# A change to a kernel

A Trainium2 kernel in raw Bass. Each change is traced through the code before it is run; then its result is given, and at the end why.

## The inputs

From the reference program:

~~~python
D_MODEL = 1024
BATCH = 1
SEQ = 1024
DEPTH = 2
GRID_W = 64
CTX_LEN = 256
CONV_WIDTH = 3
D_CONV = 512
N_DIFF_HEADS = 4
DIFF_QK_DIM = 64
DIFF_V_DIM = 128
D_ATTN = N_DIFF_HEADS * DIFF_V_DIM
N_FOURIER_GROUPS = 8
FOURIER_GROUP = D_MODEL // N_FOURIER_GROUPS
D_FF = 4 * D_MODEL
Q_BLOCK = 128
ROPE_BASE = 10000.0
LN_EPS = 1e-6
SUBLN_EPS = 1e-5
DEEPNORM_ALPHA = (2.0 * DEPTH) ** 0.25
DEEPNORM_BETA = (8.0 * DEPTH) ** -0.25
N_EVEN = (DEPTH + 1) // 2
N_ODD = DEPTH // 2
COL_CONV = 3 * D_CONV
COL_Q = N_DIFF_HEADS * 2 * DIFF_QK_DIM
COL_K = N_DIFF_HEADS * 2 * DIFF_QK_DIM
COL_V = D_ATTN
Q0 = COL_CONV
K0 = Q0 + COL_Q
V0 = K0 + COL_K
D_IN = V0 + COL_V
DEPTH_2 = 1
N_META = 16
D_MIX = D_MODEL
D_POOL = D_MIX // 4
POOL_WINDOWS = (2, 4, 8, 16)
POOL_GROUPS = len(POOL_WINDOWS)
POOL_GW = D_POOL // POOL_GROUPS
D_CONV_2 = D_MIX // 4
CONV_K = 31
D_RNN = D_MIX - D_POOL - D_CONV_2
RG_HEADS = 8
RG_HD = D_RNN // RG_HEADS
RG_CONV_K = 4
RG_C = 8.0
D_FF_2 = 4 * D_MODEL
def setup_inputs(seed=0):
    out = dict(first_inputs(seed))
    for name, value in second_inputs(seed + 1).items():
        if name != "x":
            out[name + "_2"] = value
    return out
def setup_inputs(seed=0):
    import zlib
    import numpy as np
    out = dict(_drawn_inputs(seed))
    spreads = {}
    factors = {'ctx': 4.651,
     'ada_b': 4.2,
     'lambda_qk': 8.0,
     'subln_g': 8.0,
     'convb_dw_b_2': 6.079,
     'convb_ln_g_2': 3.813,
     'convb_ln_b_2': 8.0,
     'rg_b_a_2': 31.682,
     'rg_b_x_2': 8.0,
     'pool_scale_2': 3.05}
    for name, (base, spread) in spreads.items():
        noise = np.random.default_rng([zlib.crc32(name.encode()), seed]).standard_normal(out[name].shape)
        drawn = base * np.exp(spread * noise) if base else spread * noise
        out[name] = __import__('jax').numpy.asarray(drawn.astype(out[name].dtype))
    for name, factor in factors.items():
        out[name] = (out[name] * factor).astype(out[name].dtype)
    return out
~~~

## The kernel

This version passes the check below. Parts that the changes do not touch are left out, as marked.

~~~python
import math
from contextlib import ExitStack
import numpy as np
import concourse.bass as bass
from concourse import mybir
P = 128
F32 = mybir.dt.float32
F32R = mybir.dt.float32r
ALU = mybir.AluOpType
ACT = mybir.ActivationFunctionType
AX_X = mybir.AxisListType.X
T = 1024
# ... lines 13 to 15 left out
CH = 512
NCH = T // CH
TPC = CH // P
CTX = 256
# ... lines 20 to 39 left out
N_SPLIT = 5
# ... lines 41 to 47 left out
    start, at, groups = {}, 0, []
# ... lines 49 to 60 left out
        self.sem, self.step, self.of = sem, step, of
        self.count, self.value = 0, {}
    def inc(self, *key):
        self.count += self.step
        if key and key in self.value and self.value[key] != self.count:
            raise ValueError(f"{self.sem} {key} is signalled twice or in another order")
        self.value[key] = self.count
        return self.sem, self.step
    def also(self, *key):
        self.value[key] = self.count
    def at(self, *key):
        if key not in self.value and not self.of.counting:
            raise KeyError(f"{self.sem} {key}")
        return self.sem, self.value.get(key, 0)
    def now(self):
        return self.sem, self.count
class Waits:
    def __init__(self, engine):
        self.engine, self.seen = engine, {}
    def wait_ge(self, sem, value):
        if value > self.seen.get(id(sem), 0):
            self.seen[id(sem)] = value
            self.engine.wait_ge(sem, value)
class Ring:
# ... lines 85 to 89 left out
    def take(self, on, key, *free, slot=None):
        if slot is None:
            slot = self.n % self.size
            self.n = slot + 1
        for signal, of in self.free[slot]:
            on.wait_ge(*signal.at(*of))
        self.free[slot] = free
        self.where[key] = slot
        return slot
    def of(self, *key):
        return self.where.get(key, 0)
# ... lines 101 to 106 left out
    def __init__(self, pieces, after=None, gate=None, zero=False, size=UNIT, ada=None, att=None):
        self.pieces, self.after, self.gate, self.zero = pieces, after, gate, zero
        self.size, self.ada, self.att = size, ada, att
        self.spot, self.before, self.left_by = None, [], ()
class Kernel:
# ... lines 112 to 123 left out
    def flag(self, name, step=1):
# ... lines 125 to 129 left out
    def place(self, name, at, shape, dtype=F32):
        return self.nc.alloc_sbuf_tensor_at(name, shape, dtype, offset=self.base + at)
    def allocate(self):
        self.base = (self.nc.sbuf_base + 31) // 32 * 32
        self.col_at, self.col_groups, n_cols = vector_columns()
        at = 0
# ... lines 136 to 141 left out
        self.ident = sb("ident", [P, P])
# ... lines 143 to 148 left out
        self.small = sb("small", [P, N_SMALL, 16])
# ... lines 150 to 157 left out
        self.temp = [sb(f"temp{i}", [P, CH]) for i in range(5)]
# ... lines 159 to 194 left out
        self.O = [place(f"O{i}", u_at + (8 + 16 * i) * KB, [P, TPC, HEADS * P]) for i in range(NCH)]
# ... lines 196 to 229 left out
        self.psum = self.stack.enter_context(self.nc.psum_tensor("psum", [P, 8, CH], F32))
# ... lines 231 to 237 left out
        self.banks, self.act_temp, self.stages, self.smalls = Ring(8), Ring(3), Ring(4), Ring(N_SMALL)
# ... lines 239 to 242 left out
        self.gate_turned, self.pe_done, self.ada_taken = s("gate_turned"), s("pe_done"), s("ada_taken")
        self.cc_ok, self.rooted, self.hat_ok = s("cc_ok"), s("rooted"), s("hat_ok")
        self.taken, self.hi = s("taken"), s("hi")
# ... lines 246 to 250 left out
        self.step, self.measured, self.scaled = s("dve_step"), s("measured"), s("scaled")
        self.ada_x_ok, self.mod_ok, self.lo, self.gated_ok = s("ada_x_ok"), s("mod_ok"), s("lo"), s("gated_ok")
        self.h_added, self.gate_spread = s("h_added"), s("gate_spread")
        self.dve_done, self.zeroed, self.dve_hat = s("dve_done"), s("zeroed"), s("dve_hat")
# ... lines 255 to 270 left out
        at = self.col_at[name] + i
        return self.cols[:, at:at + n]
    def bank(self, *key):
# ... lines 274 to 314 left out
        both = lambda what, h: [(what, h, c) for c in range(NCH)]
# ... lines 316 to 385 left out
        self.first, at = {}, 0
# ... lines 387 to 395 left out
    def place_units(self):
# ... lines 397 to 427 left out
        for u in self.split[:mix]:
# ... lines 429 to 439 left out
            else:
                slot = u.s % N_SPLIT
# ... lines 442 to 462 left out
        u.before = [("product", (name, blk - 1), "6")] if blk and (what, j) == ("u", 1) else left[hi] + (left[lo] if early else [])
# ... lines 464 to 467 left out
        u.hi, u.lo = (self.page_r[:, page].rearrange("p a n -> p (a n)") for page in (hi, lo))
# ... lines 469 to 489 left out
def sync_program(k, sp):
    on = Waits(sp)
    a, at = k.a, 0
    for g, used in enumerate(k.col_groups):
        sp.dma_start(k.temp[g][0:used, 0:P], a["vectors"][at:at + used, :]).then_inc(*k.vec_in[g].inc())
# ... lines 495 to 510 left out
def act_hi(k, act, on, hi, src, *key):
    return act.copy(hi, src).then_inc(*k.hi.inc(*key))
def dve_lo(k, dve, on, lo, src, hi, *key):
    on.wait_ge(*k.hi.at(*key))
    return dve.tensor_tensor(lo, src, hi.bitcast(F32), ALU.subtract).then_inc(*k.lo.inc(*key))
# ... lines 516 to 537 left out
    before = {4: 0, 5: 1, 6: 4, 7: 6}
# ... lines 539 to 545 left out
def dve_ada(k, dve, on, u, acc):
    layer, part, i = u.ada
# ... lines 548 to 551 left out
        if (layer, part) in ((0, 4), (0, 5)):
# ... lines 553 to 560 left out
    else:
        on.wait_ge(*k.ada_x_ok.at(layer, part, i - 1))
        dve.scalar_tensor_tensor(acc, u.raw, c, acc, ALU.mult, ALU.add).then_inc(*k.ada_x_ok.inc(layer, part, i))
# ... lines 564 to 570 left out
def dve_mod(k, dve, on, layer, part, conds=1):
# ... lines 572 to 580 left out
def pe_gate_row(k, pe, on, layer, which):
    banks = [k.banks.take(on, ("gate", layer, which, i), (k.gate_ok, (layer, which))) for i in range(2)]
    for i in range(KT):
        on.wait_ge(*k.gate_spread.at(layer, which, i))
        s = slice((i % 4) * P, (i % 4 + 1) * P)
        pe.matmul(k.psum[:, banks[i // 4], s], k.temp[3 + i // 4][:, s], k.ident[:], start=True, stop=True).then_inc(
# ... lines 587 to 624 left out
def dve_scale(k, dve, on, rows, rms, *key):
# ... lines 626 to 632 left out
    m.then_inc(*k.scaled.inc(*key))
# ... lines 634 to 636 left out
def pe_start(k, pe, on):
    on.wait_ge(*k.ident_ok.at())
    for g, used in enumerate(k.col_groups):
        on.wait_ge(*k.vec_in[g].at())
        b = k.banks.take(on, ("vec", g), (k.cols_ok, (g,)))
        pe.transpose(k.psum[:, b, 0:used], k.temp[g][0:used, 0:P], k.ident[0:used, 0:used]).then_inc(*k.vec_turned.inc(g))
    on.wait_ge(*k.cc_ok.at())
    for n, part in enumerate((1, 0)):
        banks = [k.banks.take(on, ("ada row", part, half), (k.ada_row_ok, (part, half))) for half in range(2)]
# ... lines 646 to 661 left out
def pool_start(k, pool, on):
    pool.memset(k.ident[:], 0.0).then_inc(*k.pool_step.inc())
# ... lines 664 to 672 left out
def act_start(k, act, on):
# ... lines 674 to 679 left out
    def hat(t):
        src, dst, _ = token_tile(k, t)
        act_root(k, act, on, P, "x", t)
        scale, bias = scale_bias(k, P, False, "x", t)
        on.wait_ge(*k.scaled.at("x", t))
# ... lines 685 to 698 left out
def dve_start(k, dve, on):
# ... lines 700 to 703 left out
    at = 0
    for g, used in enumerate(k.col_groups):
        on.wait_ge(*k.vec_turned.at(g))
        dve.tensor_copy(k.cols[:, at:at + used], k.bank("vec", g)[:, 0:used]).then_inc(*k.cols_ok.inc(g))
# ... lines 708 to 714 left out
    dve.tensor_reduce(k.lam[:, 0:2], pairs, AX_X, ALU.add).then_inc(*k.lam_ok.inc("sums"))
# ... lines 716 to 718 left out
    dve.tensor_scalar(k.lam[:, 4:5], k.lam[:, 4:5], -LAM_INIT, None, ALU.add).then_inc(*k.lam_ok.inc())
# ... lines 720 to 724 left out
    def mod(part):
        on.wait_ge(*k.ada_taken.at(0, part, KT - 1))
        for half in range(2):
            dve.tensor_copy(k.ada_rows[0:2, part, half * CH:(half + 1) * CH],
                            k.bank("ada row", part, half)[0:2, :]).then_inc(*k.ada_row_ok.inc(part, half))
# ... lines 730 to 745 left out
def act_turn_chunk(k, act, on, stage, c, scale, shift, u_free):
    u_free()
    for i in range(KT):
# ... lines 749 to 751 left out
        act.activation(v[:], k.bank("turn", stage, c, i), ACT.Identity, bias=shift(i), scale=scale(i)).then_inc(
# ... lines 753 to 755 left out
def dve_turn_chunk(k, dve, on, stage, c, between=None):
# ... lines 757 to 825 left out
        for part in range(3):
# ... lines 827 to 836 left out
def act_project(k, act, on):
# ... lines 838 to 846 left out
    scale, shift = (lambda i: k.mod[:, 0, 8 + i:9 + i]), (lambda i: k.mod[:, 0, i:i + 1])
    nothing = lambda: None
# ... lines 849 to 862 left out
    for h in range(HEADS):
# ... lines 864 to 867 left out
        act.copy(k.stage[n][:, 0:CTX], k.bank("kc", h)[:, 0:CTX]).then_inc(*k.taken.inc("kc", h))
        act_weights(k, act, on, 9 + h)
    for t in range(TT + CTT):
        on.wait_ge(*k.up_done.at("v", t))
        n = take_stage(k, on, "v", t)
        act.copy(k.stage[n][:], k.bank("v", t)).then_inc(*k.taken.inc("v", t))
# ... lines 874 to 877 left out
    for i in range(4):
        for part in range(3):
            m = 3 * i + part
            if part == 0:
                for c in range(NCH):
# ... lines 883 to 885 left out
                    act.copy(k.conv_gc[:, c * CH:(c + 1) * CH], k.bank("up", "project", ("conv", m), c)).then_inc(
# ... lines 887 to 892 left out
def dve_project(k, dve, on):
    for j in range(KT):
        v = k.temp[k.act_temp.of("ctx", j)]
        dve_lo(k, dve, on, k.Uc_lo[:, j, :], v[:, 0:CTX], k.Uc_hi[:, j, :], "uc", j)
    swap = [(i + 16) % 32 for i in range(32)]
    sw, xcos = k.temp[3], k.temp[4]
    def rope(what, h, c):
# ... lines 900 to 910 left out
        dve.tensor_tensor(st[:], sw[:], xcos[:], ALU.add).then_inc(*k.dve_done.inc(what, h, c))
# ... lines 912 to 931 left out
    for i in range(4):
        cv = k.cv[i % 2]
        for part in range(3):
            m = 3 * i + part
            for c in range(NCH):
                s = slice(c * CH, (c + 1) * CH)
                x = k.bank("up", "project", ("conv", m), c)
# ... lines 939 to 943 left out
                elif part == 2:
# ... lines 945 to 947 left out
            if part == 1:
# ... lines 949 to 952 left out
                for tap in (1, 2):
                    on.wait_ge(*k.step.now())
                    dve.scalar_tensor_tensor(cv[:], k.gv[:, tap:tap + T], w[tap], cv[:], ALU.mult, ALU.add).then_inc(
# ... lines 956 to 962 left out
def pool_project(k, pool, on):
# ... lines 964 to 974 left out
    for h in range(HEADS):
        for c in range(NCH):
            store(k.d_k[h, :, c * CH:(c + 1) * CH], k.stage[k.stages.of("k", h, c)][:], k.dve_done, "k", h, c)
        store(k.d_kc[h], k.stage[k.stages.of("kc", h)][:, 0:CTX], k.taken, "kc", h)
    for t in range(TT + CTT):
        store(k.d_v[t * P:(t + 1) * P, :], k.stage[k.stages.of("v", t)][:], k.taken, "v", t)
    for m in range(12):
        for key in ATT_IN_PROJECT.get(m, ()):
            low_att_unit(k, pool, on, k.att[key])
        if m % 3 == 2:
            for c in range(NCH):
                key = ("conv", m // 3, c)
                on.wait_ge(*k.dve_done.at("conv", m, c))
# ... lines 988 to 996 stand in the diff
    what, h, i = u.att
    KK, V = k.KK[h % 2], k.V[h % 2]
    on.wait_ge(*k.landed(u))
    k.wait_left(on, u.before)
    if what == "q":
        if h == 0:
            on.wait_ge(*k.up_done.at("v", TT + CTT - 1))
        last = act.copy(k.Q_hi[:, :, i * CH:(i + 1) * CH], u.raw[:].rearrange("p (c n) -> p c n", c=2))
    elif what == "k":
        last = act.copy(KK[:, i, 0:T], u.raw[:])
    elif what == "x":
        act.copy(KK[:, :, T:KEYS], u.raw[:, 0:2 * CTX].rearrange("p (c n) -> p c n", c=2))
        last = act.copy(V[:, 0, T:KEYS], u.raw[:, 2 * CTX:3 * CTX])
# ... lines 1010 to 1012 left out
def low_att_unit(k, engine, on, u):
    what, h, i = u.att
    KK, V = k.KK[h % 2], k.V[h % 2]
    low = slice(64, P)
# ... lines 1017 to 1023 left out
    elif what == "k":
        last = engine.tensor_tensor(KK[low, i, 0:T], u.raw[low, :], KK[low, i, 0:T].bitcast(F32), ALU.subtract)
    elif what == "x":
        engine.tensor_tensor(KK[low, :, T:KEYS], u.raw[low, 0:2 * CTX].rearrange("p (c n) -> p c n", c=2),
                             KK[low, :, T:KEYS].bitcast(F32), ALU.subtract).then_inc(*k.pool_step.inc())
        on.wait_ge(*k.pool_step.now())
        last = engine.tensor_tensor(V[:, 1, T:KEYS], u.raw[:, 2 * CTX:3 * CTX], V[:, 0, T:KEYS].bitcast(F32),
# ... lines 1031 to 1034 left out
SCORE_PARTS = ((0, CH), (CH, CH), (T, CTX))
def pe_scores(k, pe, on, i, c):
    h, qt = STEPS[i]
    s = slice(qt * P, (qt + 1) * P)
    for part, (first, n) in enumerate(SCORE_PARTS):
        k.banks.take(on, ("scores", i, c, part), (k.exp_done, (c, i)), slot=3 * c + part)
        out, keys = k.psum[:, 3 * c + part, 0:n], k.KK[h % 2][:, c, first:first + n]
        pe.matmul(out, k.Q_hi[:, c, s], keys, start=True, stop=False)
# ... lines 1043 to 1053 stand in the diff
        if i < len(STEPS):
            h, qt = STEPS[i]
            if qt == 0:
                for key in (("q", h, 0), ("k", h, 0), ("k", h, 1), ("x", h, 0)):
                    on.wait_ge(*k.att_lo.at("w", k.att[key].s))
            elif qt == TPC:
                on.wait_ge(*k.att_lo.at("w", k.att["q", h, 1].s))
            pe_scores(k, pe, on, i, 0)
        if i >= 2:
# ... lines 1063 to 1068 stand in the diff
            for c in range(2):
# ... lines 1070 to 1076 stand in the diff
            both = k.psum[:, O_BANK, 0:2 * P].rearrange("p (a n) -> p a n", a=2)
            for j in range(KEYS // P):
                on.wait_ge(*k.lo.at("PT", i - 2, j // 4))
                v = k.V[h % 2][:, :, j * P:(j + 1) * P]
                pe.matmul(both, k.PT_hi[:, j, :], v, start=j == 0, stop=False)
                m = pe.matmul(both, k.PT_lo[:, j, :], v, start=False, stop=j == KEYS // P - 1)
            m.then_inc(*k.pe_done.inc("O", i - 2))
            for what in ("x", "v"):
                k.freed[k.att[what, h, 0].s] = k.pe_done, ("O", i - 2)
    k.banks.n = 0
def units_at_step(i):
    h, qt = i // TT + 1, i % TT
    if qt == 0 and 1 <= i // TT < HEADS:
# ... lines 1090 to 1092 left out
    return {1: [("k", h, 0)], 2: [("k", h, 1)], 3: [("x", h, 0)], 4: [("v", h, 0)], 5: [("q", h, 0)]}.get(qt, [])
WEIGHTS_AT_STEP = {27: (0, 1), 32: (2,), 33: (3, 4)}
def act_attention(k, act, on):
    on.wait_ge(*k.up_done.at("project", ("conv", 11), 1))
    on.wait_ge(*k.dve_done.at("conv", 11, 1))
    def turned(i, part):
        if i:
            on.wait_ge(*k.pe_done.at("O", i - 1))
# ... lines 1101 to 1107 stand in the diff
        if c == 0:
            dst = k.prob0[i % 3]
            if i >= 3:
                on.wait_ge(*k.pe_done.at("PT", i - 3, 2))
        else:
            dst = k.prob1[i % 2]
            if i >= 2:
# ... lines 1115 to 1117 left out
    for i in range(len(STEPS) + 2):
        if 0 <= i - 1 < len(STEPS):
            p1 = k.prob1[(i - 1) % 2]
            on.wait_ge(*k.scaled.at("coefficient", i - 1))
            act.activation(p1[:], p1[:], ACT.Copy, scale=k.small[:, k.smalls.of("softmax", i - 1), 6:7]).then_inc(
                *k.act_done.inc("p1", i - 1))
        if i >= 2:
            turned(i - 2, 0)
            turned(i - 2, 1)
        if i < len(STEPS):
            exponential(i, 0)
        if i >= 2:
            turned(i - 2, 2)
        if i < len(STEPS):
# ... lines 1132 to 1141 stand in the diff
            act_hi(k, act, on, k.U_hi[:, c, j, :], k.conv_in[:, j, c * CH:(c + 1) * CH], "u", "conv", c, j)
        for key in units_at_step(i):
            act_att_unit(k, act, on, k.att[key])
        for n in WEIGHTS_AT_STEP.get(i, ()):
            act_weights(k, act, on, k.first["mix"] + n)
def dve_attention(k, dve, on):
    on.wait_ge(*k.up_done.at("project", ("conv", 11), 1))
    def maximum(c, i):
        n = k.smalls.of("softmax", i) if c else k.smalls.take(on, ("softmax", i))
        sm = k.small[:, n, :]
        on.wait_ge(*k.pe_done.at("scores", c, i))
        dve.tensor_reduce(sm[:, c:c + 1], score_columns(k, c), AX_X, ALU.max, negate=True).then_inc(
            *k.measured.inc("max", c, i))
# ... lines 1155 to 1161 stand in the diff
            maximum(0, i)
        if i >= 2:
            turned(i - 2, 0)
            turned(i - 2, 1)
        if now:
            maximum(1, i)
        if i >= 2:
# ... lines 1169 to 1179 stand in the diff
            on.wait_ge(*k.exp_done.at(1, i))
            on.wait_ge(*k.lam_ok.at())
            dve.reciprocal(sm[:, 4:6], sm[:, 2:4]).then_inc(*k.scaled.inc("sum", i))
            on.wait_ge(*k.scaled.at("sum", i))
            dve.scalar_tensor_tensor(sm[:, 6:7], sm[:, 5:6], sm[:, 2:3], k.lam[:, 4:5], ALU.mult,
                                     ALU.mult).then_inc(*k.scaled.inc("coefficient", i))
        if i >= 2 and STEPS[i - 2][0] == HEADS - 1:
            qt = STEPS[i - 2][1]
            sq, o = k.temp[3], k.O[qt // TPC][:, qt % TPC, :]
            on.wait_ge(*k.dve_done.at("O", i - 2))
            dve.tensor_tensor(sq[:], o, o, ALU.mult).then_inc(*k.step.inc())
            on.wait_ge(*k.step.now())
            dve.tensor_reduce(k.sumsq[:, qt, :], sq[:].rearrange("p (h d) -> p h d", h=HEADS), AX_X, ALU.add).then_inc(
                *k.dve_done.inc("sumsq", qt))
        if 4 <= i < 12:
            j, c = (i - 4) // 2, (i - 4) % 2
            dve_lo(k, dve, on, k.U_lo[:, c, j, :], k.conv_in[:, j, c * CH:(c + 1) * CH], k.U_hi[:, c, j, :], "u",
# ... lines 1197 to 1199 left out
def pool_attention(k, pool, on):
# ... lines 1201 to 1205 left out
    for i in range(len(STEPS) + 1):
        if i:
            p0, p1 = k.prob0[(i - 1) % 3], k.prob1[(i - 1) % 2]
            on.wait_ge(*k.att_lo.now())
            on.wait_ge(*k.act_done.at("p1", i - 1))
            pool.tensor_tensor(p0[:], p0[:], p1[:], ALU.add).then_inc(*k.pool_done.inc("mix", i - 1))
# ... lines 1212 to 1214 left out
    on.wait_ge(*k.pe_done.at("O", len(STEPS) - 1))
    for t in range(TT):
        pool.dma_start(k.H[:, t, :], x[:, t, :]).then_inc(*k.h_pool[t].inc("again"))
def u_operands(k, first, j, tt):
    s = slice((tt % TPC) * P, (tt % TPC + 1) * P)
    return k.U_hi[:, tt // TPC, first + j, s], k.U_lo[:, tt // TPC, first + j, s]
# ... lines 1221 to 1223 left out
def pe_down_tile(k, pe, on, stage, tt, units, operands, ready):
    banks = [k.banks.take(on, ("down", stage, tt, half), (k.h_added, (stage, tt, half))) for half in range(2)]
    for j, u in enumerate(units):
# ... lines 1227 to 1229 left out
        for half in range(2):
            s = slice(half * CH, (half + 1) * CH)
            m = three_passes(pe, k.psum[:, banks[half], :], l_hi, l_lo, u.hi[:, s], u.lo[:, s], j == 0, j == FB - 1)
# ... lines 1233 to 1237 left out
def dve_down_tile(k, dve, on, stage, tt, alpha, ready):
    for half in range(2):
# ... lines 1240 to 1242 left out
        acc = k.bank("down", stage, tt, half)
        if alpha == 1.0:
            m = dve.tensor_tensor(h, h, acc, ALU.add)
        else:
            m = dve.scalar_tensor_tensor(h, h, alpha, acc, ALU.mult, ALU.add)
        m.then_inc(*k.h_added.inc(stage, tt, half))
def pe_mix_out(k, pe, on):
    units = [k.unit("mix", j) for j in range(KT)]
    def heads(n):
        c, h = n // HEADS, n % HEADS
        b = k.banks.take(on, ("heads", n), (k.taken, ("heads", n)))
        on.wait_ge(*k.dve_done.at("O normed", c * TPC + TPC - 1))
        for t in range(TPC):
            m = pe.transpose(k.psum[:, b, t * P:(t + 1) * P], k.O[c][:, t, h * P:(h + 1) * P], k.ident[:])
# ... lines 1257 to 1264 left out
    for tt in range(TT):
        pe_down_tile(k, pe, on, "mix1", tt, units[FB:], lambda j, tt: u_operands(k, 4, j, tt),
                     lambda j, tt: on.wait_ge(*k.lo.at("u", "heads", tt // TPC, j)))
        pe_boundary(k, pe, on, BOUNDARY[0], tt)
def act_mix_out(k, act, on):
# ... lines 1270 to 1273 left out
    for n in range(2 * HEADS):
        c, h = n // HEADS, n % HEADS
        t = k.act_temp.take(on, ("heads", n), (k.lo, ("u", "heads", c, h)))
        on.wait_ge(*k.turned.at("heads", n))
        act.activation(k.temp[t][:], k.bank("heads", n), ACT.Copy, scale=k.softplus[:, 7, 0:1]).then_inc(
            *k.taken.inc("heads", n))
        on.wait_ge(*k.taken.at("heads", n))
        act_hi(k, act, on, k.U_hi[:, c, 4 + h, :], k.temp[t][:], "u", "heads", c, h)
# ... lines 1282 to 1286 left out
def dve_mix_out(k, dve, on):
# ... lines 1288 to 1293 left out
    for t in range(TT):
        o = k.O[t // TPC][:, t % TPC, :].rearrange("p (h d) -> p h d", h=HEADS)
        dve.tensor_tensor(o, o, k.sumsq[:, t, :].unsqueeze(2).to_broadcast([P, HEADS, P]), ALU.mult).then_inc(
            *k.dve_done.inc("O normed", t))
    ready = lambda tt: on.wait_ge(*k.h_pool[tt].at("again"))
    for tt in range(TT):
        if tt in (3, 5):
            on.wait_ge(*k.turned.at("heads", 2 * tt - 3))
            for n in range(2 * tt - 6, 2 * tt - 2):
                c, h = n // HEADS, n % HEADS
                dve_lo(k, dve, on, k.U_lo[:, c, 4 + h, :], k.temp[k.act_temp.of("heads", n)][:], k.U_hi[:, c, 4 + h, :],
# ... lines 1305 to 1314 left out
class Boundary:
    def __init__(self, name, down, rows, rms, scale, shift, from_u, fourier=False):
        self.name, self.down, self.rows, self.rms = name, down, rows, rms
        self.scale, self.shift, self.from_u, self.fourier = scale, shift, from_u, fourier
# ... lines 1319 to 1334 left out
    def place_free(self, k, on, tt):
# ... lines 1336 to 1341 left out
        elif self.name == "post2":
            on.wait_ge(*k.pe_done.at("even", KT - 1))
        else:
            on.wait_ge(*k.lo.at("u", "y", NCH - 1, KT - 1))
    def u_free(self, k, on, c):
        if self.from_u:
            on.wait_ge(*k.down_done.at(self.down, TPC - 1 if c == 0 else TT - 1, 1))
# ... lines 1349 to 1368 left out
def pe_boundary(k, pe, on, b, tt):
    if tt == TT - 2 and not b.fourier:
        pe_turn_chunk(k, pe, on, b.name, 0, [b.place(k, t) for t in range(TPC)], lambda t: on.wait_ge(*b.hat(k, t)))
def pe_boundary_rest(k, pe, on, b):
    pe_turn_chunk(k, pe, on, b.name, 1, [b.place(k, t) for t in range(TPC, TT)], lambda t: on.wait_ge(*b.hat(k, t)))
def act_boundary(k, act, on, b, tt):
    def hat(t):
        if not b.on_vector(t):
            b.place_free(k, on, t)
            scale, bias = scale_bias(k, P, b.rms, b.name, "pre", t)
            on.wait_ge(*k.scaled.at(b.name, "pre", t))
            act.activation(b.place(k, t), k.H[:, t, :], ACT.Identity, bias=bias, scale=scale).then_inc(
                *k.hat_ok.inc(b.name, t))
    def turn(n):
# ... lines 1383 to 1387 left out
        if 0 <= new < TT - 2:
            h = k.H[:, new, :]
            scale, bias = scale_bias(k, P, False, b.name, "post", new)
            on.wait_ge(*k.scaled.at(b.name, "post", new))
# ... lines 1392 to 1427 left out
def dve_boundary(k, dve, on, b, tt):
    def gain(t):
        h = k.H[:, t, :]
        mean, scale = k.small[:, k.smalls.of(b.name, "post", t), 12:13], scale_bias(k, P, True, b.name, "post", t)[0]
        on.wait_ge(*k.scaled.at(b.name, "post", t))
# ... lines 1433 to 1436 left out
        dve.scalar_tensor_tensor(h, h, scale, k.row_b[:], ALU.mult, ALU.add).then_inc(*k.dve_gained.inc(b.name, t))
# ... lines 1438 to 1445 left out
    def hat(t):
        if b.held_back(t) and b.on_vector(t):
            s, bias = scale_bias(k, P, b.rms, b.name, "pre", t)
            b.place_free(k, on, t)
            on.wait_ge(*k.scaled.at(b.name, "pre", t))
            dve.tensor_scalar(b.place(k, t), k.H[:, t, :], s, bias, ALU.mult, ALU.add).then_inc(*k.dve_hat.inc(b.name, t))
# ... lines 1452 to 1505 left out
def pool_boundary(k, pool, on, b):
    for t in range(TT - 2):
# ... lines 1508 to 1513 left out
        pool.tensor_tensor(h, h, k.row_b[:], ALU.add).then_inc(*k.pool_gained.inc(b.name, t))
# ... lines 1515 to 1519 left out
CHAIN = ("1", "6", "5", "3")
# ... lines 1521 to 1547 left out
    at = k.first[name] + 2 * FB * (blk + 1) + j
    return at if at < len(k.split) else None
def pe_mlp(k, pe, on, name, before, after):
    for blk in range(BLOCKS):
# ... lines 1552 to 1566 left out
        for tt in range(TT):
            pe_down_tile(k, pe, on, stage, tt, downs, lambda j, tt: a_operands(k, j, tt),
                         lambda j, tt: on.wait_ge(*k.lo.at("a", stage, j, tt // TPC)))
# ... lines 1570 to 1581 left out
def pe_products(k, pe, on, stage):
    at = k.banks.n
    for p in PRODUCTS:
# ... lines 1585 to 1587 left out
        for t in range(TPC):
            s = slice(t * P, (t + 1) * P)
            b = k.banks.take(on, ("product", stage, p, t), (k.h_added, (stage, p, t)),
                             slot=(at + t + (0 if p in CHAIN else TPC)) % 8)
# ... lines 1592 to 1595 left out
    k.banks.n = (at + TPC) % 8
# ... lines 1597 to 1607 left out
    hi, src = (weight_part(k, p, 0), weight_sum(k, p)) if weights else (act_part(k, p, 0), act_sum(k, p))
# ... lines 1609 to 1653 left out
    at = ADA_LANDS[e]
# ... lines 1655 to 1668 left out
def act_mlp(k, act, on, name, before, after):
    for blk in range(BLOCKS):
        stage = (name, blk)
        last = blk == BLOCKS - 1
        for q, (i, c) in enumerate(up_order(blk)):
# ... lines 1674 to 1678 left out
            act.activation(k.temp[t][:], k.bank("up", stage, i, c), ACT.Relu).then_inc(*k.relu_done.inc(stage, i, c))
            square = k.act_page[:, FB + i if last else i, c]
            on.wait_ge(*k.relu_done.at(stage, i, c))
            act.activation(square, k.temp[t][:], ACT.Square).then_inc(*k.squared.inc(stage, i, c))
# ... lines 1683 to 1708 left out
def dve_fold(k, dve, on, stage, j):
# ... lines 1710 to 1713 left out
    dve.tensor_tensor(total, a[:, j, 1], a[:, j + 2, 1], ALU.add).then_inc(*k.folded.inc(stage, "5", j))
# ... lines 1715 to 1740 left out
def dve_mlp(k, dve, on, name, before, alpha, after):
    for blk in range(BLOCKS):
# ... lines 1743 to 1765 left out
        if not last:
            if blk:
                ready = lambda tt: on.wait_ge(*k.h_added.at((name, blk - 1), "3", TPC - 1))
# ... lines 1769 to 1783 left out
        ready = lambda tt: on.wait_ge(*k.h_added.at((name, blk - 1), "3", TPC - 1))
# ... lines 1785 to 1836 left out
def dve_odd_fold(k, dve, on, t):
# ... lines 1838 to 1845 left out
    temp = k.fold_temp[t % 2]
    dve.tensor_tensor(temp[:], k.XF[:, t, :], k.XF[:, t + ODD_TILES, :], ALU.subtract).then_inc(
        *k.dve_done.inc("odd fold", t))
    if t == ODD_TILES - 1:
        on.wait_ge(*k.dve_done.at("odd fold", t))
        dve.tensor_tensor(k.XF[:, t, :], k.XF[:, t, :], k.XF[:, t + ODD_TILES, :], ALU.add).then_inc(
            *k.dve_done.inc("sum", t))
    dve_lo(k, dve, on, odd_fold(k, 1, t), groups(temp[:]), odd_fold(k, 0, t), "fold", t)
def pool_folds(k, pool, on):
    x = [k.XF[:, t, :] for t in range(TT)]
    for t in range(ODD_TILES - 1):
        on.wait_ge(*k.dve_done.at("odd fold", t))
        pool.tensor_tensor(x[t], x[t], x[t + ODD_TILES], ALU.add).then_inc(*k.pool_done.inc("sum", t))
    on.wait_ge(*k.pool_done.at("sum", 2))
    pool.tensor_tensor(x[4], x[0], x[2], ALU.subtract).then_inc(*k.pool_done.inc("even fold", 1, 0))
    pool.tensor_tensor(x[5], x[0], x[2], ALU.add).then_inc(*k.pool_done.inc("even fold", 0, 0))
    for which, src in ((1, x[4]), (0, x[5])):
        on.wait_ge(*k.hi.at("even fold", which, 0))
        on.wait_ge(*k.pool_done.at("even fold", which, 0))
        pool.tensor_tensor(even_fold(k, 1, 2 * which), groups(src), even_fold(k, 0, 2 * which).bitcast(F32),
                           ALU.subtract).then_inc(*k.pool_done.inc("even low", which))
def pe_fourier(k, pe, on):
    tables = [k.unit("table", i) for i in range(4)]
    banks = []
    for t in range(ODD_TILES):
# ... lines 1871 to 1873 left out
        at = t % 2 * CH
        for g in range(KT):
# ... lines 1876 to 1879 left out
            if t == ODD_TILES - 1:
                m.then_inc(*k.pe_done.inc("odd", g))
    for u in tables[0:2]:
        k.freed[u.s] = k.pe_done, ("odd", KT - 1)
    def evens(g):
        u = tables[2]
        on.wait_ge(*k.lo.at("w", u.s))
        on.wait_ge(*k.pool_done.at("even low", 0))
# ... lines 1888 to 1895 left out
        m.then_inc(*k.pe_done.inc("even", g))
    def channels(g):
# ... lines 1898 to 1901 left out
        for half in range(2):
# ... lines 1903 to 1912 left out
            if half:
                m.then_inc(*k.pe_done.inc("y1", g))
# ... lines 1915 to 1946 left out
def act_fourier(k, act, on):
# ... lines 1948 to 1952 left out
    def odds(g):
        on.wait_ge(*k.pe_done.at("odd", g))
        if g == 0:
            on.wait_ge(*k.lo.at("even fold", 0, 1))
            on.wait_ge(*k.pool_done.at("even low", 0))
        act.activation(k.odd_hi[:, g], k.bank("odd", g).rearrange("p (a n) -> p a n", a=2), ACT.Copy,
                       scale=k.mod[:, 1, 8 + g:9 + g]).then_inc(*k.hi.inc("odd", g))
    def evens(g):
        on.wait_ge(*k.pe_done.at("even", g))
        if g >= 2:
            on.wait_ge(*k.pe_done.at("y1", g - 2))
        for n, (src, dst) in enumerate(even_parts(k, 0, g)):
            act.activation(dst, src, ACT.Copy, scale=k.mod[:, 1, 8 + g:9 + g]).then_inc(*k.hi.inc("even", g, n))
    def channels(g):
        on.wait_ge(*k.pe_done.at("y1", g))
# ... lines 1968 to 1972 left out
    at = k.first["fout"]
# ... lines 1974 to 1989 left out
def dve_fourier(k, dve, on):
    x = [k.XF[:, t, :] for t in range(TT)]
    on.wait_ge(*k.pool_done.at("sum", 2))
    on.wait_ge(*k.dve_done.at("sum", 3))
    dve.tensor_tensor(x[6], x[1], x[3], ALU.subtract).then_inc(*k.dve_done.inc("even fold", 1, 1))
    dve.tensor_tensor(x[7], x[1], x[3], ALU.add).then_inc(*k.dve_done.inc("even fold", 0, 1))
# ... lines 1996 to 2010 left out
    def evens(g):
        scale = k.mod[:, 1, 8 + g:9 + g]
        on.wait_ge(*k.hi.at("even", g, 1))
        ends, first = k.bank("even", g)[:, 256::P], k.first_sum[:, g, :]
        e_hi, e_lo = k.even_hi[g % 2], k.even_lo[g % 2]
        dve.scalar_tensor_tensor(first, ends, scale, k.shift_sum[:, g, :], ALU.mult, ALU.add).then_inc(*k.step.inc())
# ... lines 2017 to 2030 left out
    at = k.first["fout"]
# ... lines 2032 to 2094 left out
    first = sum(n for of, n in TAPS_BEHIND.items() if of < m)
# ... lines 2096 to 2122 left out
def pe_turn_taps(k, pe, on):
    on.wait_ge(*k.dve_done.at("tap", CONV_K - 1, 0))
    on.wait_ge(*k.dve_done.at("tap", CONV_K - 1, 1))
    for pair in range(TPC):
# ... lines 2127 to 2131 left out
        last.then_inc(*k.pe_done.inc("dw", pair))
def pe_turn_back(k, pe, on):
    for pair in range(TPC):
# ... lines 2135 to 2143 left out
        last.then_inc(*k.pe_done.inc("back", pair))
def pe_mixers(k, pe, on):
# ... lines 2146 to 2175 left out
    small = k.unit("small")
    on.wait_ge(*k.lo.at("w", small.s))
    for c in range(NCH):
# ... lines 2179 to 2185 left out
        last.then_inc(*k.pe_done.inc("pointwise", c))
        for i in range(2):
# ... lines 2188 to 2190 left out
            three_passes(pe, k.psum[:, n, :], small.hi[:, i * P:(i + 1) * P], small.lo[:, i * P:(i + 1) * P], hi, lo,
                         True, True).then_inc(*k.pe_done.inc("group", i, c))
    k.freed[small.s] = k.pe_done, ("group", 1, 1)
def pe_gates(k, pe, on, j):
    rg = k.unit("rg")
    on.wait_ge(*k.lo.at("w", rg.s))
    for which in range(2):
        for c, at, size in RG_PARTS:
# ... lines 2199 to 2202 left out
            three_passes(pe, k.psum[:, n, 0:size], rg.hi[:, s], rg.lo[:, s], hi, lo, True, True).then_inc(
# ... lines 2204 to 2206 left out
def pe_out2(k, pe, on):
    units = [k.unit("out2", j) for j in range(KT)]
    ready = lambda first: lambda j, tt: on.wait_ge(*k.lo.at("u", "y", tt // TPC, first + j))
# ... lines 2210 to 2216 left out
def act_mixers(k, act, on):
    b = BOUNDARY[3]
    at = k.first["in2"]
# ... lines 2220 to 2222 left out
    scale, bias = scale_bias(k, META, True, "meta")
    on.wait_ge(*k.scaled.at("meta"))
    act.activation(k.meta_hat[:], k.meta_raw[:], ACT.Identity, bias=bias, scale=scale).then_inc(*k.hat_ok.inc("meta"))
    def normed_taps():
        for pair in range(TPC):
# ... lines 2228 to 2231 left out
            for i in range(2):
                scale, bias = scale_bias(k, P, False, "dw", 2 * pair + i)
                on.wait_ge(*k.scaled.at("dw", 2 * pair + i))
# ... lines 2235 to 2238 left out
    for m, c in IN2_ORDER:
# ... lines 2240 to 2260 left out
        elif m >= GELU:
            t = k.act_temp.take(on, ("gelu", m, c), (k.gelu_out[k.act_temp.n % 3], (m, c)))
            on.wait_ge(*in2_done(k, m, c))
            act.activation(k.temp[t][:], in2_bank(k, m, c), ACT.Gelu_apprx_tanh).then_inc(*k.taken.inc("in2", m, c))
# ... lines 2265 to 2273 left out
        if m == 12:
            for c in range(NCH):
                for j in range(2):
                    on.wait_ge(*k.pe_done.at("back", 2 * c + 1))
# ... lines 2278 to 2285 left out
    def mixed(c):
        on.wait_ge(*k.pe_done.at("pointwise", c))
        for j in range(2):
            act_hi(k, act, on, k.U_hi[:, c, 2 + j, :], k.bank("pointwise", c, j), "u", "y", c, 2 + j)
        for i in range(2):
            t = k.act_temp.take(on, ("group", i, c), (k.lo, ("u", "y", c, i)))
            on.wait_ge(*k.pe_done.at("group", i, c))
# ... lines 2293 to 2309 left out
        for c, at, size in RG_PARTS:
# ... lines 2311 to 2322 left out
        act.activation(w_a, w_r, ACT.Exp, scale=k.softplus[:, 5, j:j + 1]).then_inc(*k.act_done.inc("exp", j))
        act.activation(w_t, w_r, ACT.Tanh, scale=k.softplus[:, 6, j:j + 1]).then_inc(*k.act_done.inc("tanh", j))
# ... lines 2325 to 2335 left out
    at = k.first["out2"]
    for first in (0, 2):
# ... lines 2338 to 2351 left out
    at = k.first["in2"]
# ... lines 2353 to 2376 left out
        for of in in2_parts(POOLED + i):
# ... lines 2378 to 2391 left out
        for p0, src, w in parts:
# ... lines 2393 to 2492 left out
        for c, at, size in RG_PARTS:
# ... lines 2494 to 2517 left out
    at = k.first["out2"]
# ... lines 2519 to 2547 left out
    scale, bias = scale_bias(k, P, True, "final", tt)
# ... lines 2549 to 2571 left out
    on = Waits(pe)
# ... lines 2573 to 2583 left out
    on = Waits(act)
# ... lines 2585 to 2595 left out
    on = Waits(dve)
# ... lines 2597 to 2607 left out
    on = Waits(pool)
# ... lines 2609 to 2680 left out
~~~

## The check

Each version is built for the chip and then run in the instruction-level simulator with its race detector on. The run must end, and the outputs must be finite and agree with the reference within bounds. A version can fail by a data race, a semaphore race, a deadlock, NaN or inf, wrong values, a read of memory that it has not written, or a refusal by the build. The simulator fills memory that was never written with NaN and refuses most reads of bytes that still belong to an earlier tile.

## Change 1, to the kernel above

~~~diff
--- before.py
+++ after.py
@@ -988,9 +988,12 @@
                 pool.dma_start(k.d_conv[m // 3, :, c * CH:(c + 1) * CH], k.stage[k.stages.of(*key)][:]).then_inc(
                     *k.store[k.stages.of(*key)].inc(*key))
 T_PARTS = ((0, 4), (4, 4), (8, 2))
-T_BANKS = (6, 7, 6)
+T_PLACES = ((6, 0), (7, 0), (5, CTX))
 O_BANK = 7
 STEPS = [(h, qt) for h in range(HEADS) for qt in range(TT)]
+def turned_columns(k, part):
+    bank, at = T_PLACES[part]
+    return k.psum[:, bank, at:at + T_PARTS[part][1] * P]
 def score_columns(k, c):
     return k.psum[:, 3 * c:3 * c + 3, :].rearrange("p b n -> p (b n)")[:, 0:KEYS]
 def act_att_unit(k, act, on, u):
@@ -1043,11 +1046,15 @@
         m = pe.matmul(out, k.Q_lo[:, c, s], keys, start=False, stop=True)
     m.then_inc(*k.pe_done.inc("scores", c, i))
 def pe_turn_weights(k, pe, on, i, part):
-    (first, n), b = T_PARTS[part], T_BANKS[part]
+    first, n = T_PARTS[part]
     p0 = k.prob0[i % 3]
-    k.banks.take(on, ("PT", i, part), (k.lo, ("PT", i, part)), slot=b)
+    if part < 2:
+        k.banks.take(on, ("PT", i, part), (k.lo, ("PT", i, part)), slot=T_PLACES[part][0])
+    elif i:
+        on.wait_ge(*k.lo.at("PT", i - 1, part))
+    out = turned_columns(k, part)
     for j in range(n):
-        m = pe.transpose(k.psum[:, b, j * P:(j + 1) * P], p0[:, (first + j) * P:(first + j + 1) * P], k.ident[:])
+        m = pe.transpose(out[:, j * P:(j + 1) * P], p0[:, (first + j) * P:(first + j + 1) * P], k.ident[:])
     m.then_inc(*k.pe_done.inc("PT", i, part))
 def pe_attention(k, pe, on):
     for i in range(len(STEPS) + 2):
@@ -1063,6 +1070,7 @@
             on.wait_ge(*k.pool_done.at("mix", i - 2))
             pe_turn_weights(k, pe, on, i - 2, 0)
             pe_turn_weights(k, pe, on, i - 2, 1)
+            pe_turn_weights(k, pe, on, i - 2, 2)
         if i < len(STEPS):
             pe_scores(k, pe, on, i, 1)
             k.freed[k.att["q", h, qt // TPC].s] = k.pe_done, ("scores", 1, i)
@@ -1070,7 +1078,6 @@
                 k.freed[k.att["k", h, c].s] = k.pe_done, ("scores", 1, i)
         if i >= 2:
             h, qt = STEPS[i - 2]
-            pe_turn_weights(k, pe, on, i - 2, 2)
             for key in (("x", h, 0), ("v", h, 0)):
                 on.wait_ge(*k.att_lo.at("w", k.att[key].s))
             k.banks.take(on, ("O", i - 2), (k.dve_done, ("O", i - 2)), slot=O_BANK)
@@ -1101,7 +1108,7 @@
         on.wait_ge(*k.pe_done.at("PT", i, part))
         first, n = T_PARTS[part]
         hi = k.PT_hi[:, first:first + n, :].rearrange("p k n -> p (k n)")
-        act_hi(k, act, on, hi, k.psum[:, T_BANKS[part], 0:n * P], "PT", i, part)
+        act_hi(k, act, on, hi, turned_columns(k, part), "PT", i, part)
     def exponential(i, c):
         sm = k.small[:, k.smalls.of("softmax", i), :]
         on.wait_ge(*k.measured.at("max", c, i))
@@ -1132,10 +1139,6 @@
             exponential(i, 1)
         if i >= 2:
             on.wait_ge(*k.pe_done.at("O", i - 2))
-            on.wait_ge(*k.scaled.at("sum", i - 2))
-            t = k.act_temp.take(on, ("O", i - 2), (k.dve_done, ("O", i - 2)))
-            act.activation(k.temp[t][:, 0:P], k.psum[:, O_BANK, P:2 * P], ACT.Copy,
-                           scale=k.small[:, k.smalls.of("softmax", i - 2), 4:5]).then_inc(*k.taken.inc("O", i - 2))
         if 4 <= i < 12:
             j, c = (i - 4) // 2, (i - 4) % 2
             on.wait_ge(*k.conv_read.at())
@@ -1155,7 +1158,7 @@
     def turned(i, part):
         first, n = T_PARTS[part]
         hi, lo = (x[:, first:first + n, :].rearrange("p k n -> p (k n)") for x in (k.PT_hi, k.PT_lo))
-        dve_lo(k, dve, on, lo, k.psum[:, T_BANKS[part], 0:n * P], hi, "PT", i, part)
+        dve_lo(k, dve, on, lo, turned_columns(k, part), hi, "PT", i, part)
     for i in range(len(STEPS) + 2):
         now = i < len(STEPS)
         if now:
@@ -1169,11 +1172,13 @@
             turned(i - 2, 2)
         if i >= 2:
             h, qt = STEPS[i - 2]
-            low = k.temp[k.act_temp.of("O", i - 2)][:, 0:P]
-            on.wait_ge(*k.taken.at("O", i - 2))
-            dve.scalar_tensor_tensor(k.O[qt // TPC][:, qt % TPC, h * P:(h + 1) * P], k.psum[:, O_BANK, 0:P],
-                                     k.small[:, k.smalls.of("softmax", i - 2), 4:5], low, ALU.mult,
-                                     ALU.add).then_inc(*k.dve_done.inc("O", i - 2))
+            o = k.O[qt // TPC][:, qt % TPC, h * P:(h + 1) * P]
+            on.wait_ge(*k.pe_done.at("O", i - 2))
+            dve.tensor_reduce(o, k.psum[:, O_BANK, 0:2 * P].rearrange("p (a n) -> p n a", a=2), AX_X, ALU.add).then_inc(
+                *k.step.inc())
+            on.wait_ge(*k.step.now())
+            dve.tensor_scalar(o, o, k.small[:, k.smalls.of("softmax", i - 2), 4:5], None, ALU.mult).then_inc(
+                *k.dve_done.inc("O", i - 2))
         if now:
             sm = k.small[:, k.smalls.of("softmax", i), :]
             on.wait_ge(*k.exp_done.at(0, i))
~~~

### Trace

1. Hunks in order.
 - `T_BANKS` becomes `T_PLACES`. Part 2 of the turned weights moves from bank 6 column 0 to bank 5 column 256. `turned_columns` is new.
 - `pe_turn_weights`: parts 0 and 1 still take ring slots 6 and 7. Part 2 takes no slot and waits `k.lo.at("PT", i - 1, part)`.
 - `pe_attention`: part 2 moves ahead of `pe_scores(k, pe, on, i, 1)`; the later call is removed.
 - `act_attention`: `turned` reads `turned_columns`; the copy of `O_BANK` columns 128:256 goes, with its `scaled` wait, its `act_temp.take` and its `taken` signal.
 - `dve_attention`: `turned` reads `turned_columns`; O becomes a `tensor_reduce` from bank 7 into `o`, then an in-place `tensor_scalar`.

2. Columns. `T_PARTS[2]` is (8, 2), so the slice is bank 5, 256:512, exactly inside the 512-column bank. `score_columns(k, 1)` is banks 3 to 5 flattened, 0:1280: 512 + 512 + 256, so bank 5 columns 0:256. `SCORE_PARTS[2] = (T, CTX)` writes `psum[:, 5, 0:256]`. No byte is shared, but the bank is.

3. Do the shared bank's written-bits spoil values? `pe_scores` part 2 has `start=True`, which clears the bits of all of bank 5 on the written quadrants. The Trainium skill's PSUM page says only bits are cleared and not data, so finished transposes keep their bytes. The transposes fall between complete score groups in PE order, never between the `start=True` and `stop=True` matmuls of one part. Values stand.

4. Reuse of columns 256:512 by the next step. For step 0 there is no PT wait, but `pe_scores(0, 1)` and `(1, 1)` have already taken slot 5 and met its earlier occupant's frees. For step 1 the wait is `lo("PT", 0, 2)`; for step 31 it is `lo("PT", 30, 2)`. `dve_lo` itself waits `hi`, so the ACT read is covered too. Writing over unread transposes is excluded.

5. Does the new order make a cycle? PE trip i=3 turns step 1 and waits `lo("PT", 0, 2)`. DVE signals it in trip 2 after `maximum(1, 2)`, which needs `pe_done("scores", 1, 2)` from PE trip 2. ACT's `hi("PT", 0, 2)` is in its trip 2 after `exponential(2, 0)`, which needs only `scores(0, 2)`. All lie earlier on PE. Slot 6 now frees on `lo("PT", 0, 0)`, and slot 7 on `dve_done("O", 0)`, which needs `pe_done("O", 0)` from PE trip 2. The last trips, 32 and 33, have no scores; turning step 31 in trip 33 waits on step 30's lows from trip 32. No cycle.

6. The O arithmetic. `both` is [P, 2, 128]: index 0 the product with V high, index 1 with V low. `"p (a n) -> p n a"` reduced on X sums the two, then multiplies by `sm[:, 4:5]`, the reciprocal; the old form scaled each and added. The same value results. The reduce has one PSUM input; its output goes to `k.O`, which defaults to F32. `tensor_scalar` reads SBUF with a [P, 1] scalar, and `k.step.now()` stands between the two. The reciprocal of step i-2 was made by DVE and waited by DVE two trips before. Legal and ordered.

7. The removed ACT block took `act_temp`, whose later users find slots through `of` and `n`; the printed takes carry their own frees. Bank 7 is now read only by DVE, and the next part 1 waits `dve_done("O", ...)`. The old chain also said something else: `dve_done("O", i-3)` followed `taken("O", i-3)`, and that ACT copy stood after `exponential(i-1, 1)` on ACT's queue. That link is gone.

8. Is the new write of bank 5 ordered after ACT's score read? PE trip i turns step i-2 part 2 before `pe_scores(i, 1)`, so before the take that waits `exp_done(1, i-1)`. The waits in front, apart from those on `att_lo` in trips with `qt` 0 or `TPC`, are:
 - `exp_done(0, i-1)`, from `pe_scores(i, 0)`;
 - `pool_done("mix", i-2)`, resting on `act_done("p1", i-2)`, issued at the start of ACT trip i-1;
 - `lo("PT", i-3, 0)`, `dve_done("O", i-3)` and `lo("PT", i-3, 2)`, whose ACT part is the `hi` before `exponential(i-1, 1)`.

 ACT trip i-1 runs p1(i-2), turned 0 and 1, exp 0, turned 2, exp 1. Every wait is met by something before exp 1. With i=5, the transposes of step 3 may write bank 5 while ACT's `exponential(4, 1)` still reads bank 5 columns 0:256. At i=2 slot 7 carries no attention O either, so DVE's `maximum(1, 1)` is not ordered by it; ACT's `exponential(1, 1)`, which follows that maximum, is again not waited for. The exponential's body is partly left out, but `exp_done(1, i)` frees banks 3 to 5, so it is the reader.

9. The opposite direction. After part 2, PE goes straight to `pe_scores(i, 1)`, whose slot 5 frees on `exp_done(1, i-1)`. That was signalled in ACT trip i-1. ACT reads bank 5 columns 256:512 in trip i, by `turned(i - 2, 2)`, after `exponential(i, 0)`. No wait on PE covers `hi("PT", i-2, 2)`; the next one is `lo("PT", i-2, 2)` before the O matmuls (j // 4 = 2), after the scores are written. So scores part 2 into bank 5 and ACT's read of bank 5 have no order either way, in every trip 2 to 31. Since part 2 takes no ring slot, the ring does not know of that reader.

10. A third pair: ACT's `turned(i-2, 2)` and DVE's `maximum(1, i)` both read bank 5 in trip i. DVE places the maximum before its own `turned(i-2, 2)`, and ACT's read waits only on `pe_done("PT", i-2, 2)`. The two reads are unordered.

11. Does disjointness of columns excuse this? The PSUM page says a collision is per bank and 32-partition quadrant, not per address: a TensorE write against a ScalarE access at disjoint columns raises it, read pairs of two engines included. All operands span 128 partitions, so no quadrant separates them. By rough durations, a 1280-element exponential or Pool add is over a microsecond, so a given run might keep the pairs apart in time; that is timing, not order.

12. Weighing. Values, bounds, operands and progress hold. The fault met first is bank 5: PE transposes or scores write it with no order against ACT's reads of the same bank, from trip 2 on. The forecast is a PSUM bank conflict reported as a data race. The doubt is whether the detector judges by bank or by bytes; by bytes alone the version would go through.

Verdict before the run: it fails with a data race (chance of passing: 30 in 100).

### Result

The version failed with a data race.

~~~text
PsumBankConflict: PSUM bank conflict (core 0): PE WRITE(psum) and the earlier DVE READ(psum) both use PSUM bank 5, partitions 0-31, and nothing orders them: the earlier instruction is DVE instruction #261 and engine PE is only synchronized with DVE instructions through #260.
Prior Instruction I-21025 : DVE TensorReduce wait:S[pe_done]>=4 out=[dt.float32@small_56_set+177:[[384, 128], [1, 1]]] in=[dt.float32@psum_set+1536:[[4096, 128], [1, 1280]]] op=AluOpType.max axis=AxisListType.X negate=True  update:S[measured]++1
Current Instruction I-1830 :  PE Matmult out=[dt.float32@psum_set+2816:[[4096, 128], [1, 128]]] in=[dt.float32@ident_49_set:[[128, 128], [1, 128]], dt.float32@prob00_94_set+1024:[[1280, 128], [1, 128]]] start_tensor_calc=True stop_tensor_calc=True is_transpose=True tile_size=(128, 128) tile_position=(0, 0) 
~~~

## Trying a fix

Step 8 found it at i=2: the Matmult at psum+2816 (bank 5, column 256) is step 0's part 2 transpose; DVE #261 is `maximum(1, 1)`. Steps 9 and 10 hold too. Waits needed: `exp_done(1, i-1)`, then part 2's lows before the scores; DVE must turn before maximum.

~~~diff
--- before.py
+++ after.py
@@ -1051,6 +1051,9 @@
     if part < 2:
         k.banks.take(on, ("PT", i, part), (k.lo, ("PT", i, part)), slot=T_PLACES[part][0])
-    elif i:
-        on.wait_ge(*k.lo.at("PT", i - 1, part))
+    else:
+        if i + 1 < len(STEPS):
+            on.wait_ge(*k.exp_done.at(1, i + 1))
+        if i:
+            on.wait_ge(*k.lo.at("PT", i - 1, part))
     out = turned_columns(k, part)
     for j in range(n):
@@ -1073,4 +1076,6 @@
             pe_turn_weights(k, pe, on, i - 2, 2)
         if i < len(STEPS):
+            if i >= 2:
+                on.wait_ge(*k.lo.at("PT", i - 2, 2))
             pe_scores(k, pe, on, i, 1)
             k.freed[k.att["q", h, qt // TPC].s] = k.pe_done, ("scores", 1, i)
@@ -1167,8 +1172,7 @@
             turned(i - 2, 0)
             turned(i - 2, 1)
+            turned(i - 2, 2)
         if now:
             maximum(1, i)
-        if i >= 2:
-            turned(i - 2, 2)
         if i >= 2:
             h, qt = STEPS[i - 2]
~~~

Bank 5 now passes in one chain: scores, maximum, exponential, transposes, ACT high, DVE low, next scores. The new risk is a cycle, but ACT reaches the high part after `exponential(i, 0)`, and DVE no longer needs `scores(1, i)` before the low. The last step has no exponential after it, so its wait is bounded. What remains is a fault in left-out lines that leaned on the removed ACT copy; a pass is likely. Chance of passing: 86 in 100.

The patched version passed the check.

The pass confirms that the two waits and the earlier low on DVE order bank 5 without a cycle; the patched version was not run on a chip. The patch cures the fault and keeps part 2 in bank 5, turned before the scores. It gives up the overlap of `pe_scores(k, pe, on, i, 1)` with part 2's reads. Its parts 0 and 1 use banks 3 and 4, so the new wait on `lo` could stand before its part 2 alone. For the reported pair the cure rests on `exp_done(1, 1)`, which follows DVE's maximum because `exponential` waits `k.measured.at("max", c, i)`; the line that signals `exp_done` is left out.

## Why change 1 failed

The PSUM page of the Trainium skill gives the rule: accesses by two engines must be ordered per bank and quadrant, not per byte. Before the change `T_BANKS = (6, 7, 6)` kept part 2 out of the score banks, and its ring take in slot 6 told PE of the earlier readers. Banks 3 to 5 held scores alone during attention. The change put part 2 of step i-2 in bank 5, ahead of `pe_scores(k, pe, on, i, 1)`, whose ring take holds PE's wait for `exp_done(1, i-1)`.

A chip would be harmed if the accesses overlap: the page reports collisions at disjoint columns, with wrong data read. Not run there.

The trace in hindsight. The forecast was right. Step 8 decided it: it names the unwaited `exp_done(1, i-1)` and, for i=2, "DVE's `maximum(1, 1)` is not ordered by it", the reported pair.

Step 12 is false where it says "The fault met first is bank 5: PE transposes or scores write it with no order against ACT's reads": the first report is PE against DVE's maximum read.

The result settles step 12's doubt: the columns are disjoint, so the detector judges by bank. The pairs of steps 9 and 10 follow from the printed lines but were not reported; the patched version orders them by the wait on part 2's low before the scores. Step 8 admitted that the exponential's body is partly left out, which the reported pair does not need. Step 11's durations were an estimate.

Step 7 is false where it says "Bank 7 is now read only by DVE": ACT still reads part 1 of the turned weights there by `turned(i - 2, 1)`, and only O in that bank is left to DVE alone. Step 10's "waits only on" is too narrow as well, since ACT's `turned` also waits `k.pe_done.at("O", i - 1)` from the second step on; that wait does not order the two reads, so its conclusion stands.

To carry over. When a PSUM result moves into the unused columns of another result's bank, list every engine that touches that bank in the same 32-partition quadrants and check that waits, direct or through a chain, order each pair of accesses by different engines, starting with the first trip, where ring slots may have no earlier occupant from the same loop to order by.
